# A change to a kernel

A Trainium2 kernel in Tile. Each change is traced through the code before it is run; then its result is given, and at the end why.

## The inputs

From the reference program:

~~~python
D_MODEL = 1024
BATCH = 1
SEQ = 512
DEPTH = 1
MEM_LEN = 256
ROPE_THETA = 10000.0
EPS = 1e-6
Q_BLOCK = 128
DSA_HEADS = 8
DSA_HEAD_DIM = 64
IDX_HEADS = 8
IDX_DIM = 64
TOPK_MAX = 256
MLA_HEADS = 8
MLA_NOPE = 64
MLA_ROPE = 32
MLA_QK = MLA_NOPE + MLA_ROPE
MLA_V = 64
MLA_Q_RANK = 256
MLA_KV_RANK = 128
MEM_HEADS = 4
MEM_HEAD_DIM = 64
N_GROUPS = 4
EXPERTS_PER_GROUP = 4
N_EXPERTS = N_GROUPS * EXPERTS_PER_GROUP
TOPK_IN_GROUP = 2
D_EXPERT = 256
DSA_WIDTH = DSA_HEADS * DSA_HEAD_DIM
MLA_WIDTH = MLA_HEADS * MLA_V
IN_SIZES = (DSA_WIDTH, DSA_HEAD_DIM, DSA_HEAD_DIM, IDX_HEADS * IDX_DIM, IDX_DIM, IDX_HEADS,
            MLA_Q_RANK, MLA_KV_RANK, MLA_ROPE, D_MODEL, D_MODEL)
IN_OFFSETS = tuple(int(v) for v in np.cumsum(IN_SIZES)[:-1])
N_IN = int(sum(IN_SIZES))
DEPTH_2 = 2
HEAD_DIM = 64
ROPE_DIM = HEAD_DIM // 4
ROPE_THETA_2 = 500000.0
FOX_HEADS = D_MODEL // (2 * HEAD_DIM)
NSA_HEADS = D_MODEL // (2 * HEAD_DIM)
NSA_KV_GROUPS = 2
CMP_BLOCK = 32
def setup_inputs(seed=0):
    out = dict(first_inputs(seed))
    for name, value in second_inputs(seed + 1).items():
        if name != "x":
            out[name + "_2"] = value
    return out
def setup_inputs(seed=0):
    import zlib
    import numpy as np
    out = dict(_drawn_inputs(seed))
    spreads = {}
    factors = {'dsa_q_norm_g': 8.0,
     'dsa_k_norm_g': 5.503,
     'mla_cq_norm_g': 7.129,
     'mla_ckv_norm_g': 7.236,
     'mla_q_norm_g': 8.0,
     'mla_k_norm_g': 7.876,
     'mem_x_norm_g': 5.473,
     'mem_q_norm_g': 7.843,
     'mem_k_norm_g': 8.0,
     'ev_cmp_pos_k_2': 200.0,
     'ev_cmp_pos_v_2': 78.064,
     'od_lambda_2': 8.0,
     'od_subln_g_2': 200.0,
     'moe_norm_g': 7.529,
     'moe_expert_bias': 8.0,
     'sandwich_g_2': 3.141,
     'mem_norm_g_2': 20.501}
    for name, (base, spread) in spreads.items():
        noise = np.random.default_rng([zlib.crc32(name.encode()), seed]).standard_normal(out[name].shape)
        drawn = base * np.exp(spread * noise) if base else spread * noise
        out[name] = __import__('jax').numpy.asarray(drawn.astype(out[name].dtype))
    for name, factor in factors.items():
        out[name] = (out[name] * factor).astype(out[name].dtype)
    return out
~~~

## The kernel

This version passes the check below. Parts that the changes do not touch are left out, as marked.

~~~python
import math
from contextlib import ExitStack
import numpy as np
import concourse.bass as bass
import concourse.tile as tile
from concourse import mybir
from concourse._compat import with_exitstack
F32 = mybir.dt.float32
F32R = mybir.dt.float32r
I32 = mybir.dt.int32
AF = mybir.ActivationFunctionType
OP = mybir.AluOpType
AX = mybir.AxisListType
PSUM = bass.MemoryType.PSUM
T = 512
D = 1024
EPS = 1e-6
NEG = -1e30
PICKED = -3e38
LAM_INIT = 0.8 - 0.6 * math.exp(-0.3)
FFN_GROUPS = (8, 8, 6)
NEXP = 16
SLOTS = 512
def kt(w):
    return w.reshape(w.shape[0] // 128, 128, w.shape[1]).transpose(1, 0, 2)
def ftile(w, j, n=1):
    p = kt(w)
    return np.concatenate([p[:, :, (j + i) * 128:(j + i + 1) * 128].reshape(128, -1) for i in range(n)], axis=1)
def kcols(w, k, groups):
    r = w[k * 128:(k + 1) * 128]
    return np.concatenate([r[:, a:b] for a, b in groups], axis=1)
IN1 = ((640, 1152), (1152, 1216), (512, 576), (576, 640), (1608, 1640), (1480, 1608), (1216, 1224))
IN2 = ((0, 512), (1224, 1480))
EV1 = ((0, 1024),)
EV2 = ((1024, 1536), (2056, 2312), (1536, 1544), (2824, 2848))
EV3 = ((1544, 2056), (2312, 2824))
def chunk_plan():
    p = []
    def add(key, cols, f):
        if isinstance(key[0], tuple):
            key = key[0] + key[1:]
        p.append((key, cols, f))
    def kouter(key, name, l, groups, ks=8):
        n = sum(b - a for a, b in groups)
        for k in range(ks):
            add((key, k), n, lambda a, k=k: kcols(a[name][l], k, groups))
    def tiles(key, name, l, j0, j1, per=1, off=0, k=8):
        for j in range(j0, j1, per):
            add((key, j), per * k * 128, lambda a, j=j: ftile(a[name][l][:, off:], j, per))
    def rows(key, names, l, n, per, cols):
        for c in range(n):
            def f(a, c=c):
                ws = [a[x][l] for x in names]
                w = np.concatenate(ws, axis=1)
                return kt(w)[:, c * per:(c + 1) * per].reshape(128, -1)
            add((key, c), per * cols, f)
    kouter('in1', 'w_in', 0, IN1)
    kouter('in2', 'w_in', 0, IN2)
    tiles('gd', 'w_in', 0, 0, 8, off=1640)
    tiles('gm', 'w_in', 0, 0, 8, off=2664)
    for k in range(2):
        add(('uq', k), 768, lambda a, k=k: kcols(a['mla_w_uq'][0], k, ((0, 768),)))
    def ukv(a):
        w = a['mla_w_ukv'][0].reshape(128, 8, 2, 64)
        return w.transpose(0, 2, 1, 3).reshape(128, 1024)
    add(('ukv', 0), 1024, ukv)
    def brd(a, j):
        w = a['w_branch_dsa'][0].reshape(2, 4, 64, D).transpose(1, 0, 2, 3).reshape(512, D)
        return ftile(w, j, 2)
    for j in range(0, 8, 2):
        add(('brd', j), 1024, lambda a, j=j: brd(a, j))
    rows('mkv', ('mem_w_kv',), 0, 4, 2, 512)
    tiles('brm', 'w_branch_mla', 0, 0, 8, per=2, k=4)
    tiles('wout', 'w_out', 0, 0, 8)
    rows('mq', ('mem_w_q',), 0, 2, 4, 256)
    tiles('mo', 'mem_w_o', 0, 0, 8, per=4, k=2)
    for e in range(NEXP + 1):
        if e < NEXP:
            for c in range(4):
                def gu(a, e=e, c=c):
                    w = np.concatenate([a['moe_w_gate'][0][e], a['moe_w_up'][0][e]], axis=1)
                    return kt(w)[:, 2 * c:2 * c + 2].reshape(128, 1024)
                add(('eg', e, c), 1024, gu)
        if e > 0:
            for c in range(2):
                add(('ed', e - 1, c), 1024, lambda a, e=e - 1, c=c: a['moe_w_down'][0][e][c * 128:(c + 1) * 128])
    kouter('ev1', 'ev_w_in_2', 0, EV1)
    kouter('ev2', 'ev_w_in_2', 0, EV2)
    kouter('ev3', 'ev_w_in_2', 0, EV3)
    for kvi, n in enumerate(('ev_cmp_w1_k_2', 'ev_cmp_w1_v_2')):
        for c in range(2):
            add(('cw1', kvi, c), 1024, lambda a, n=n, c=c: kt(a[n][0])[:, 8 * c:8 * c + 8].reshape(128, 1024))
    for l in range(2):
        if l == 0:
            tiles('evo', 'ev_w_out_2', 0, 0, 8)
        else:
            for r in range(3):
                kouter('od%d' % (r + 1), 'od_w_in_2', 0, ((1024 * r, 1024 * r + 1024),))
            tiles('odo', 'od_w_out_2', 0, 0, 8)
        rows(('kv2', l), ('ca_wk_2', 'ca_wv_2'), l, 4, 2, 512)
        rows(('cq2', l), ('ca_wq_2',), l, 2, 4, 256)
        tiles(('co2', l), 'ca_wo_2', l, 0, 8, per=4, k=2)
        f0 = 0
        for gi, nf in enumerate(FFN_GROUPS):
            for f in range(f0, f0 + nf):
                add(('fg', l, f), 1024, lambda a, l=l, f=f: ftile(a['ffn_wg_2'][l], f))
                add(('fu', l, f), 1024, lambda a, l=l, f=f: ftile(a['ffn_wu_2'][l], f))
            for j in range(8):
                add(('fd', l, gi, j), nf * 128,
                    lambda a, l=l, j=j, f0=f0, nf=nf: ftile(a['ffn_wd_2'][l][f0 * 128:(f0 + nf) * 128], j))
            f0 += nf
    return p
WHOLE = ('cw1',)
PCOL = {}
CMOE = {}
EVC = {}
BROW = {}
CST = {}
def layout_sizes():
    o = 0
    for n, w in (('g_attn', 8), ('g_memx', 8), ('g_mem', 8), ('g_moe', 8), ('g_cq', 2), ('g_ckv', 1),
                 ('sand', 96), ('g_mem2', 16), ('subln', 1)):
        PCOL[n] = (o, w)
        o += w
    PCOL['_'] = o
    o = 0
    for n, w in (('dsa_q', 64), ('dsa_k', 64), ('mla_q', 96), ('mla_k', 96), ('mem_q', 64), ('mem_k', 64)):
        BROW[n] = (o, w)
        o += w
    BROW['_'] = o
    o = 0
    for n, w in (('ident', 128), ('mask', 512), ('freq', 40)):
        CST[n] = (o, w)
        o += w
    CST['_'] = o
    o = 0
    for n, w in (('before', 128), ('ones', 128), ('iota', 16), ('base', 16), ('bias', 16), ('tok', 4)):
        CMOE[n] = (o, w)
        o += w
    CMOE['_'] = o
    o = 0
    for n, w in (('upto', 128), ('cmask', 128), ('pos', 32), ('w2k', 128), ('w2v', 64), ('fb', 8)):
        EVC[n] = (o, w)
        o += w
    EVC['_'] = o
layout_sizes()
def pack(a):
    a = {k: np.asarray(v) for k, v in a.items()}
    out = {}
    plan = chunk_plan()
    out['wall'] = np.concatenate([np.ascontiguousarray(f(a), dtype=np.float32).reshape(-1) for _, _, f in plan])
    x = a['x'][0]
    out['xT'] = np.ascontiguousarray(kt(x.T))
    out['xtok'] = np.ascontiguousarray(kt(x))
    for n, m in (('mem', a['mem'][0]), ('mem2', a['mem_2'][0])):
        out[n + 'T'] = np.ascontiguousarray(kt(m.T))
        out[n + 'tok'] = np.ascontiguousarray(kt(m))
    out['pos'] = np.ascontiguousarray(np.concatenate(
        [a['positions'][0].reshape(4, 128).T, a['positions_2'][0].reshape(4, 128).T], axis=1))
    def col(v):
        return v.reshape(-1, 128).T
    pc = [col(a['attn_norm_g'][0]), col(a['mem_x_norm_g'][0]), col(a['mem_norm_g'][0]), col(a['moe_norm_g'][0]),
          col(a['mla_cq_norm_g'][0]), col(a['mla_ckv_norm_g'][0]),
          col(a['sandwich_g_2'].reshape(-1)), col(a['mem_norm_g_2'].reshape(-1)), col(a['od_subln_g_2'][0])]
    out['pcol'] = np.ascontiguousarray(np.concatenate(pc, axis=1))
    out['brow'] = np.concatenate([a[n][0].reshape(-1) for n in (
        'dsa_q_norm_g', 'dsa_k_norm_g', 'mla_q_norm_g', 'mla_k_norm_g', 'mem_q_norm_g', 'mem_k_norm_g')])
    f1 = np.power(np.float64(10000.0), -(np.arange(32, dtype=np.float32) / np.float32(32)).astype(np.float64))
    f2 = np.power(np.float64(500000.0), -(np.arange(0, 16, 2, dtype=np.float32) / np.float32(16)).astype(np.float64))
    freq = np.concatenate([f1, f2]).astype(np.float32)
    i = np.arange(128)
    tri = np.where(i[None, :] <= i[:, None], 0.0, NEG).astype(np.float32)
    cst = [np.eye(128, dtype=np.float32), np.zeros((128, 384), np.float32), tri,
           np.broadcast_to(freq[None], (128, 40))]
    def row(v):
        return np.broadcast_to(np.asarray(v, np.float32)[None], (128, len(v)))
    out['cmoe'] = np.ascontiguousarray(np.concatenate([
        (i[:, None] < i[None, :]).astype(np.float32), np.ones((128, 128), np.float32), row(np.arange(16) - 64),
        row(np.arange(16) * SLOTS), row(a['moe_expert_bias'][0]), (i[:, None] + 128 * np.arange(4)).astype(np.float32)],
        axis=1))
    out['gmoe'] = np.ascontiguousarray(a['moe_norm_g'][0])
    out['wr'] = np.ascontiguousarray(kt(np.concatenate([a['moe_w_group'][0], a['moe_w_expert'][0]], axis=1)))
    q = i[:, None, None] + 128 * np.arange(4)[None, :, None]
    c = np.arange(32)[None, None, :]
    cmask = np.where((c < 31) & (16 * c + 31 <= q), 0.0, NEG).astype(np.float32).reshape(128, 128)
    w2k = a['ev_cmp_w2_k_2'][0]
    out['evc'] = np.ascontiguousarray(np.concatenate([
        (i[:, None] <= i[None, :]).astype(np.float32), cmask,
        a['ev_cmp_pos_k_2'][0].reshape(16, 128).T, a['ev_cmp_pos_v_2'][0].reshape(16, 128).T,
        w2k, w2k, a['ev_cmp_w2_v_2'][0], row(a['ev_fox_fbias_2'][0])], axis=1))
    out['lam'] = np.ascontiguousarray(a['od_lambda_2'][0].reshape(-1))
    tab = np.zeros((NEXP * SLOTS, 4), np.int32)
    tab[:, 1] = T + np.arange(NEXP * SLOTS) % 128
    out['table'] = tab.view(np.float32)
    out['cst'] = np.ascontiguousarray(np.concatenate(cst, axis=1).astype(np.float32))
    return out
@with_exitstack
def body(ctx: ExitStack, tc: tile.TileContext, io, dbg=None):
    nc = tc.nc
    V, A, G, PE, SP = nc.vector, nc.scalar, nc.gpsimd, nc.tensor, nc.sync
    big = ctx.enter_context(tc.tile_pool(name="big", bufs=16))
    pt = ctx.enter_context(tc.tile_pool(name="pt", bufs=21))
    wpool = ctx.enter_context(tc.tile_pool(name="wp", bufs=4))
    small = ctx.enter_context(tc.tile_pool(name="small", bufs=1))
    const = ctx.enter_context(tc.tile_pool(name="const", bufs=1))
    dram = ctx.enter_context(tc.tile_pool(name="dram", bufs=1, space=bass.MemoryType.DRAM))
    psum = ctx.enter_context(tc.tile_pool(name="ps", bufs=8, space=PSUM))
    ctx.enter_context(tc.manual_schedule())
    def q4(name, shape=(128, 2048), dt=F32):
        return big.tile(list(shape), dt, name=name, tag="q4")
    def tl(name, shape=(128, 512), dt=F32):
        return pt.tile(list(shape), dt, name=name, tag="t")
    def sm(name, n, dt=F32):
        assert n <= 64
        return small.tile([128, n], dt, name=name, tag="s" if n <= 8 else "m", bufs=32 if n <= 8 else 7)
    def bank(shape=(128, 512), dt=F32):
        return psum.tile(list(shape), dt, name="bank", tag="b")
    def f32(ap):
        return ap.bitcast(F32)
    def drain(gen):
        for _ in gen or ():
            pass
    def dbg_stop(name):
        if dbg is None or dbg.get('stop') != name:
            return False
        for j in range(8):
            SP.dma_start(io['out_0'][:, j], X(j))
        return True
    cst = const.tile([128, CST['_']], F32, name="cst")
    pcol = const.tile([128, PCOL['_']], F32, name="pcol")
    brow = const.tile([128, BROW['_']], F32, name="brow")
    posi = const.tile([128, 8], I32, name="posi")
    ones = const.tile([128, 1], F32, name="ones")
    def cs(n):
        o, w = CST[n]
        return cst[:, o:o + w]
    def pc(n, i=0):
        o, _ = PCOL[n]
        return pcol[:, o + i:o + i + 1]
    def br(n):
        o, w = BROW[n]
        return brow[:, o:o + w]
    ident = cs('ident')
    identr = const.tile([128, 128], F32R, name="identr")
    def mask(qt):
        m = cs('mask')
        return m[:, 384 - 128 * qt:512]
    plan = chunk_plan()
    offs = np.cumsum([0] + [128 * c for _, c, _ in plan])
    AHEAD, SPLIT = 2, 1
    ws = {'dma': 0, 'split': 0, 'pos': 0}
    raws, his, los = {}, {}, {}
    def w_dma(i):
        key, c, _ = plan[i]
        raws[i] = wpool.tile([128, c], F32, name="wraw", tag="raw", bufs=3)
        src = bass.AP(tensor=io['wall'].tensor, offset=io['wall'].offset + int(offs[i]), ap=[[c, 128], [1, c]])
        SP.dma_start(raws[i], src)
    def w_split(i):
        c = plan[i][1]
        his[i] = wpool.tile([128, c], F32R, name="whi", tag="hi", bufs=2)
        A.activation(his[i], raws[i], AF.Copy)
        los[i] = wpool.tile([128, c], F32R, name="wlo", tag="lo", bufs=2)
        V.tensor_sub(los[i], raws.pop(i), f32(his[i]))
    def prefetch(upto):
        while ws['dma'] < min(upto, len(plan)):
            w_dma(ws['dma'])
            ws['dma'] += 1
    def weight(*key):
        i = ws['pos']
        assert plan[i][0] == key, (plan[i][0], key)
        ws['pos'] += 1
        prefetch(i + AHEAD + 1)
        while ws['split'] < min(i + SPLIT + 1, len(plan)):
            if plan[ws['split']][0][0] not in WHOLE:
                w_split(ws['split'])
            ws['split'] += 1
        return his.pop(i), los.pop(i)
    def weight_raw(*key):
        i = ws['pos']
        assert plan[i][0] == key and key[0] in WHOLE, (plan[i][0], key)
        ws['pos'] += 1
        prefetch(i + AHEAD + 1)
        ws['split'] = max(ws['split'], i + 1)
        return raws.pop(i)
    state = {'act': None}
    def lnexp():
        if state['act'] != 'lnexp':
            A.preload_act_table_set('natural_log_exp_and_others')
            state['act'] = 'lnexp'
    def tables(name):
        state['act'] = name
    def rstd(ss, n, dim, eps=EPS):
        lnexp()
        v = sm("rv", n)
        V.tensor_scalar(v, ss, 1.0 / dim, eps, op0=OP.mult, op1=OP.add)
        y = sm("ry", n)
        A.activation(y, v, AF.Ln)
        A.activation(y, y, AF.Exp, scale=-0.5)
        u = sm("ru", n)
        V.tensor_mul(u, y, y)
        V.scalar_tensor_tensor(u, u, -0.5, v, op0=OP.mult, op1=OP.mult)
        r = sm("rr", n)
        V.scalar_tensor_tensor(r, u, 1.5, y, op0=OP.add, op1=OP.mult)
        return r
    def bcast_rows(r, n=4):
        b = bank()
        for i in range(n):
            PE.transpose(b[:, i * 128:(i + 1) * 128], r[:, i:i + 1].to_broadcast([128, 128]), ident)
        R = tl("R")
        A.activation(R[:, :n * 128], b[:, :n * 128], AF.Copy)
        return R
    def mm3(out, sh, sl, mh, ml, start, stop):
        PE.matmul(out, sh, mh, start=start, stop=False)
        PE.matmul(out, sh, ml, start=False, stop=False)
        PE.matmul(out, sl, mh, start=False, stop=stop)
    def split_to(hi, lo, src, scale=None):
        if scale is None:
            A.activation(hi, src, AF.Copy)
            V.tensor_sub(lo, src, f32(hi))
        else:
            A.activation(hi, src, AF.Copy, scale=scale)
            V.scalar_tensor_tensor(lo, src, scale, f32(hi), op0=OP.mult, op1=OP.subtract)
    def proj_tok(keys, groups, HH, HL, evac, ntt=4, nk=8, per=1, ncols=None, hook=None):
        banks = {(tt, g): bank() for tt in range(ntt) for g in range(len(groups))}
        for k in range(nk):
            if k % per == 0:
                wh, wl = weight(*keys[k // per])
            o = (k % per) * (ncols or 0)
            for tt in range(ntt):
                sh, sl = HH(k)[:, tt * 128:(tt + 1) * 128], HL(k)[:, tt * 128:(tt + 1) * 128]
                for g, (c, n) in enumerate(groups):
                    PE.matmul(banks[tt, g][:, :n], sh, wh[:, o + c:o + c + n], start=(k == 0), stop=False)
                    PE.matmul(banks[tt, g][:, :n], sh, wl[:, o + c:o + c + n], start=False, stop=False)
                for g, (c, n) in enumerate(groups):
                    PE.matmul(banks[tt, g][:, :n], sl, wh[:, o + c:o + c + n], start=False, stop=(k == nk - 1))
                if k == nk - 1:
                    if tt == 0:
                        drain(hook)
                    evac(tt, [banks[tt, g][:, :n] for g, (c, n) in enumerate(groups)])
            if hook is not None:
                next(hook, None)
    def proj_feat(out, wh, wl, HH, HL, nk=8, cols=slice(None), w0=0, start=True, stop=True):
        for k in range(nk):
            o = w0 + k * 128
            mm3(out, wh[:, o:o + 128], wl[:, o:o + 128], HH(k)[:, cols], HL(k)[:, cols],
                start and k == 0, stop and k == nk - 1)
    def attention(units, la=3):
        n = len(units)
        for s in range(n + la + 4):
            u = s - la - 3
            if 0 <= u < n:
                for f in units[u].get('after', ()):
                    f()
            u = s - la - 1
            if 0 <= u < n:
                U = units[u]
                w = U['w']
                V.tensor_sub(U['ptl'], U['tb'][:, :w].rearrange("p (a b) -> p a b", b=128), f32(U['pth']))
                U['tb'] = None
            u = s - la
            if 0 <= u < n:
                U = units[u]
                w = U['w']
                tb = bank()
                for j in range(w // 128):
                    PE.transpose(tb[:, j * 128:(j + 1) * 128], U['p'][:, j * 128:(j + 1) * 128], ident)
                U['pth'], U['ptl'] = U['dest']()
                A.activation(U['pth'], tb[:, :w].rearrange("p (a b) -> p a b", b=128), AF.Copy)
                U['tb'] = tb
                U['p'] = None
            u = s - 1
            if 0 <= u < n:
                U = units[u]
                U['norm'](U)
            for i in (range(3) if s == 0 else (s + 2,)):
                if i < n:
                    for f in units[i].get('pre', ()):
                        f()
            if s < n:
                U = units[s]
                w = U['w']
                U['st'] = sm("st", 8)
                for m, key in enumerate(('s', 's2')):
                    if key not in U:
                        continue
                    b = bank()
                    ops = U[key]()
                    for i, (l, r) in enumerate(ops):
                        PE.matmul(b[:, :w], l, r, start=(i == 0), stop=(i == len(ops) - 1))
                    p = U['p2' if m else 'p'] = tl("p")
                    mx, l = U['st'][:, 2 * m:2 * m + 1], U['st'][:, 2 * m + 1:2 * m + 2]
                    V.tensor_tensor_reduce(p[:, :w], b[:, :w], U['mask'](), -U['scale'], 3e38, OP.add, OP.min, mx)
                    A.activation(p[:, :w], p[:, :w], AF.Exp, bias=mx, scale=-1.0, accum_out=l)
            yield
    def pt_tiles(H, shape):
        if 'pt' not in H:
            H['pt'] = [q4("pt", shape, F32R) for _ in range(2)]
        return H['pt']
    def softmax_norm(U):
        st, w = U['st'], U['w']
        V.reciprocal(st[:, 4:5], st[:, 1:2])
        G.tensor_scalar(U['p'][:, :w], U['p'][:, :w], st[:, 4:5], 0.0, op0=OP.mult, op1=OP.add)
    def causal_dest(PTh, PTl, qt):
        a = 128 * qt
        e = a + 384 * qt + 128
        def v(t):
            if qt == 0:
                return t[:, None, a:a + 128]
            return bass.AP(tensor=t.tensor, offset=t.offset + a, ap=[list(t.ap[0]), [384, qt + 1], [1, 128]])
        return v(PTh), v(PTl)
    def pv_causal(b, Vh, Vl, PTh, PTl, first, last):
        for kb in range(4):
            n = 512 - 128 * kb
            mh, ml = PTh[:, 512 * kb:512 * kb + n], PTl[:, 512 * kb:512 * kb + n]
            mm3(b[:, 128 * kb:], Vh(kb), Vl(kb), mh, ml, first and kb == 0, last and kb == 3)
    SP.dma_start(pcol, io['pcol'])
    x0 = [q4("x0", (128, 4, 512)) for _ in range(2)]
    for k in range(8):
        SP.dma_start(x0[k // 4][:, k % 4], io['xT'][:, k])
        if k < 3:
            prefetch(k + 1)
    SP.dma_start(cst, io['cst'])
    A.activation(identr, ident, AF.Copy)
    SP.dma_start(posi, io['pos'])
    xt = [q4("xt", (128, 2, 1024)) for _ in range(2)]
    for i in range(2):
        SP.dma_start(xt[i], io['xtok'][:, 2 * i:2 * i + 2])
    b0 = io['brow']
    SP.dma_start(brow, bass.AP(tensor=b0.tensor, offset=b0.offset, ap=[[0, 128], [1, BROW['_']]]))
    lnexp()
    V.memset(ones, 1.0)
    def new_h():
        HH = [q4("hh", (128, 4, 512), F32R) for _ in range(2)]
        HL = [q4("hl", (128, 4, 512), F32R) for _ in range(2)]
        return (lambda k: HH[k // 4][:, k % 4]), (lambda k: HL[k // 4][:, k % 4])
    HH, HL = new_h()
    w_split(0)
    ws['split'] = 1
    for k in range(8):
        split_to(HH(k), HL(k), x0[k // 4][:, k % 4], pc('g_attn', k))
    def tok_rstd(xt, n, name):
        ssx = sm("ssx", n)
        scr = q4("scr", (128, 1024))
        for tt in range(n):
            A.activation(scr, xt(tt), AF.Square, accum_out=ssx[:, tt:tt + 1])
        return rstd(ssx, n, D)
    def sincos(ang, nfree, phase, out):
        kk = tl("kk", (128, 256))
        w = kk[:, :nfree]
        V.tensor_scalar(w, ang, 1.0 / (2 * math.pi), phase / (2 * math.pi), op0=OP.mult, op1=OP.add)
        V.tensor_scalar(w, w, 12582912.0, None, op0=OP.add)
        V.tensor_scalar(w, w, -12582912.0, None, op0=OP.add)
        c1 = 6.28125
        c2 = float(np.float32(np.floor((2 * math.pi - c1) * 2 ** 22) / 2 ** 22))
        c3 = 2 * math.pi - c1 - c2
        V.scalar_tensor_tensor(out, w, -c1, ang, op0=OP.mult, op1=OP.add)
        V.scalar_tensor_tensor(out, w, -c2, out, op0=OP.mult, op1=OP.add)
        V.scalar_tensor_tensor(out, w, -c3, out, op0=OP.mult, op1=OP.add)
        lim = 3.1415925
        if phase:
            V.tensor_scalar(out, out, phase, lim, op0=OP.add, op1=OP.min)
        else:
# ... lines 463 to 465 left out
    def swap_halves(dst, src, S, half, nh):
        V.tensor_mul(dst[..., :half], src[..., half:2 * half], S[..., :half])
        V.tensor_mul(dst[..., half:2 * half], src[..., :half], S[..., half:])
    cos2 = const.tile([128, 4, 16], F32, name="cos2")
    sin2 = const.tile([128, 4, 16], F32, name="sin2")
    tabs = {}
    r1 = {}
    def prelude():
# ... lines 474 to 500 left out
        for n in ('dsa_q', 'dsa_k'):
            g = br(n)
            CS = tl("CS" + n, (128, 4, 128))
            C, S = CS[:, :, :64], CS[:, :, 64:]
# ... lines 505 to 508 left out
        for n in ('mla_q', 'mla_k'):
            g = br(n)
            CS = tl("CS" + n, (128, 4, 128))
            C, S = CS[:, :, :96], CS[:, :, 96:]
# ... lines 513 to 524 left out
    IK, DK, DV, KPE, CKV, IW = (slice(a, b) for a, b in
                                ((0, 64), (64, 128), (128, 192), (192, 224), (224, 352), (352, 360)))
    def ev1(tt, bs):
        r = r1['r'][:, tt:tt + 1]
        A.activation(qi[:, tt], bs[0], AF.Copy, scale=r)
        V.tensor_scalar(g2[:, tt], bs[1], r, None, op0=OP.mult)
# ... lines 531 to 538 left out
    def rope64(t, tt, C, S, nh, bc):
        a = tl("ra", (128, nh, 64))
        Cb = C[:, tt, None, :].to_broadcast([128, nh, 64]) if bc else C
        Sb = S[:, tt, None, :].to_broadcast([128, nh, 64]) if bc else S
        G.tensor_mul(a, t, Cb)
        b = tl("rb", (128, nh, 64))
        swap_halves(b, t, Sb, 32, nh)
        V.tensor_add(t, a, b)
    def ev2(tt, bs):
        A.activation(qa[:, tt], bs[0], AF.Copy, scale=r1[:, tt:tt + 1])
        V.tensor_scalar(cq[tt], bs[1], r1[:, tt:tt + 1], None, op0=OP.mult)
    def key_stack(src, K, nt=4):
        kd = tl("kd", (128, nt, 128))
        G.tensor_scalar(kd[:, :, :64], src, 1.0, 0.0, op0=OP.mult, op1=OP.add)
        G.tensor_scalar(kd[:, :, 64:], src, 1.0, 0.0, op0=OP.mult, op1=OP.add)
        b = bank()
        for tt in range(nt):
            PE.transpose(b[:, tt * 128:(tt + 1) * 128], kd[:, tt], ident)
        split_to(K[0], K[1], b[:, :nt * 128])
    def query_stack(Q, src, n):
        qs = tl("qs", (128, n, 128), F32R)
        A.activation(qs[:, :, :64], src, AF.Copy)
        V.tensor_sub(qs[:, :, 64:], src, f32(qs[:, :, :64]))
        b = bank()
        for i in range(n):
            PE.transpose(b.bitcast(F32R)[:, i * 128:(i + 1) * 128], qs[:, i], identr)
        A.activation(Q, b[:, :n * 128], AF.Copy)
    KI = [tl("ki1", dt=F32R), tl("ki2", dt=F32R)]
    KA = [tl("ka1", dt=F32R), tl("ka2", dt=F32R)]
# ... lines 568 to 599 left out
    VA = [va[:, 0], va[:, 1]]
# ... lines 601 to 620 left out
    def latents():
        CQ = q4("cqT", (128, 4, 512), F32R)
        CK = [tl("ckT", dt=F32R) for _ in range(2)]
# ... lines 624 to 633 left out
    def index_scores():
        groups = [(t, hg) for t in (1, 2, 3) for hg in range(2)]
        Qs = {}
        def prep(i):
            t, hg = groups[i]
            Qs[i] = tl("qit", (128, 4, 128), F32R)
            query_stack(Qs[i].rearrange("p a b -> p (a b)"),
                        qi[:, t, hg * 256:(hg + 1) * 256].rearrange("p (h d) -> p h d", d=64), 4)
        prep(0)
        for i, (t, hg) in enumerate(groups):
# ... lines 644 to 648 left out
            Q = Qs.pop(i)
# ... lines 650 to 663 left out
    def topk_rounds(qt):
        w = 128 * (qt + 1)
        s_ = sc[qt]
        for i in range(16):
            m8 = sm("m8", 8)
            V.max(m8, s_[:, :w])
            V.match_replace(s_[:, :w], m8, s_[:, :w], PICKED)
            if i == 15:
                V.tensor_scalar(s_[:, :w], s_[:, :w], -2e38, NEG, op0=OP.is_gt, op1=OP.mult)
            yield
# ... lines 674 to 692 left out
    OA = [q4("oa", (128, 4, 512), F32R) for _ in range(2)]
    def dsa_units():
        us = []
        for qt in range(4):
            ob = {}
            for hg in range(2):
                Q = {}
                def prep(qt=qt, hg=hg, Q=Q):
                    Q['t'] = tl("qt", (128, 4, 128), F32R)
                    query_stack(Q['t'].rearrange("p a b -> p (a b)"),
                                qa[:, qt, hg * 256:(hg + 1) * 256].rearrange("p (h d) -> p h d", d=64), 4)
                def pv(qt=qt, hg=hg, Q=Q, ob=ob):
                    if hg == 0:
                        ob['b'] = bank()
                    b = ob['b']
                    sl = slice(0, 128) if hg == 0 else slice(64, 192)
                    for kb in range(qt + 1):
                        mm3(b, VA[0][:, kb, sl], VA[1][:, kb, sl], Q['pt'][0][:, kb], Q['pt'][1][:, kb],
                            hg == 0 and kb == 0, hg == 1 and kb == qt)
                    if hg == 1:
                        bv = b.rearrange("p (h q) -> p h q", q=128)
                        o = [OA[i][:, :, qt * 128:(qt + 1) * 128] for i in range(2)]
                        split_to(o[0], o[1], bv)
# ... lines 716 to 727 left out
    def chain(*gens):
        for g in gens:
            yield from g
# ... lines 731 to 746 left out
    CQ, CK = latents()
    mq = [q4("mq", (128, 4, 4, 96)) for _ in range(2)]
    mk = [q4("mk", (128, 4, 4, 96)) for _ in range(2)]
    VM = [q4("vm", (128, 4, 512), F32R) for _ in range(2)]
    def evk(tt, bs):
        for a in range(2):
            A.activation(mk[a][:, tt, :, :64], bs[0][:, a * 256:(a + 1) * 256].rearrange("p (h d) -> p h d", d=64),
                         AF.Copy)
            G.tensor_copy(mk[a][:, tt, :, 64:], kpe[:, tt, None, :].to_broadcast([128, 4, 32]))
        split_to(VM[0][:, tt], VM[1][:, tt], bs[1])
    def evq(tt, bs):
        A.activation(mq[0][:, tt].rearrange("p h d -> p (h d)"), bs[0], AF.Copy)
        V.tensor_copy(mq[1][:, tt].rearrange("p h d -> p (h d)"), bs[1])
# ... lines 760 to 762 left out
    def mla_norm(a):
# ... lines 764 to 774 left out
        for tt in range(4):
            for i, (t, n) in enumerate(((mq[a], 'mla_q'), (mk[a], 'mla_k'))):
                C, S = tabs[n]
# ... lines 778 to 784 left out
    def branch_dsa():
        for j in range(8):
            if j % 2 == 0:
                wh, wl = weight('brd', j)
            b = bank()
            proj_feat(b, wh, wl, lambda k: OA[0][:, k], lambda k: OA[1][:, k], nk=4, w0=(j % 2) * 512)
            g = gates['gd', j]
            V.scalar_tensor_tensor(g, g, 1.0, b, op0=OP.add, op1=OP.mult)
            yield
# ... lines 794 to 798 left out
    OB = [q4("ob", (128, 4, 512), F32R) for _ in range(2)]
    def head_units(nh, prep, s_ops, pv, scale, norm=softmax_norm):
        us = []
        for h in range(nh):
            H = {}
            def pre(h=h, H=H):
                prep(h, H)
# ... lines 806 to 816 left out
    def mla_prep(h, H):
        for n, src in (('q', mq), ('k', mk)):
            b = bank()
            for tt in range(4):
                PE.transpose(b[:96, tt * 128:(tt + 1) * 128], src[h // 4][:, tt, h % 4], ident)
            H[n] = [tl("m" + n, dt=F32R) for _ in range(2)]
            split_to(H[n][0][:96], H[n][1][:96], b[:96])
    def mla_s(h, H, qt, w):
        q = [t[:96, qt * 128:(qt + 1) * 128] for t in H['q']]
        k = [t[:96, :w] for t in H['k']]
        return [(q[0], k[0]), (q[0], k[1]), (q[1], k[0])]
    def mla_pv(h, H):
        b = bank()
        c = (h // 2) * 128
        pv_causal(b, lambda kb: VM[0][:, kb, c:c + 128], lambda kb: VM[1][:, kb, c:c + 128],
                  H['pt'][0], H['pt'][1], True, True)
        p = slice((h % 2) * 64, (h % 2) * 64 + 64)
        split_to(OB[0][p, h // 2], OB[1][p, h // 2], b[p])
# ... lines 835 to 858 left out
        def ev(tt, bs):
            A.activation(kk[:, tt], bs[0][:, :256], AF.Copy, scale=r[:, tt:tt + 1])
            v = bs[0][:, 256:].rearrange("p (a b d) -> p a b d", a=2, b=2)
            d = [vp[:, i, tt].rearrange("p a (c d) -> p a c d", d=64)[:, :, 0:3:2] for i in range(2)]
            for a in range(2):
                split_to(d[0][:, a], d[1][:, a], v[:, a], r[:, tt:tt + 1])
# ... lines 865 to 874 left out
    def head_norm(t, n, g):
        ss = sm("hn", 4 * n)
        for tt in range(n):
            s_ = tl("sqh", (128, 4, 64))
            A.activation(s_, t[:, tt].rearrange("p (h d) -> p h d", d=64), AF.Square)
            V.tensor_reduce(ss[:, 4 * tt:4 * tt + 4], s_, axis=AX.X, op=OP.add)
        r = rstd(ss, 4 * n, 64)
        for tt in range(n):
            x = t[:, tt].rearrange("p (h d) -> p h d", d=64)
            V.tensor_mul(x, x, r[:, 4 * tt:4 * tt + 4, None].to_broadcast([128, 4, 64]))
            G.tensor_mul(x, x, br(g)[:, None, :].to_broadcast([128, 4, 64]))
    mkv = mem_kv('mem', [('mkv', c) for c in range(4)], lambda k: pc('g_mem', k), 'mem_k')
    drain(mkv)
    MH, ML = new_h()
# ... lines 889 to 901 left out
    def X(j):
        return xs[j // 4][:, j % 4]
    class Stat:
        def __init__(self):
            self.acc = None
        def add(self, src):
            if self.acc is None:
                self.acc = tl("acc")
                A.activation(self.acc, src, AF.Square)
            else:
                s_ = tl("sqs")
                A.activation(s_, src, AF.Square)
                G.tensor_add(self.acc, self.acc, s_)
        def rstd(self):
            b = bank()
            for tt in range(4):
                PE.matmul(b[:, tt:tt + 1], self.acc[:, tt * 128:(tt + 1) * 128], ones, start=True, stop=True)
            s_ = sm("ssb", 4)
            V.tensor_copy(s_, b[:, :4])
            return rstd(s_, 4, D)
# ... lines 922 to 937 left out
    H = new_h()
# ... lines 939 to 941 left out
    def cross_attention(name, qkeys, okey, H, st, qnorm, gain, Hn, each=None, finish=None):
        qc = q4("qc", (128, 4, 256))
        rr = {}
        def ev(tt, bs):
            if tt == 0:
                rr['r'] = st.rstd()
            A.activation(qc[:, tt], bs[0], AF.Copy, scale=rr['r'][:, tt:tt + 1])
# ... lines 949 to 952 left out
        OC = q4("oc", (128, 2, 2, 512), F32R)
        us = []
        ob = {}
        for h in range(4):
            S = {}
            def pre(h=h, S=S):
                S['q'] = tl("qt", (128, 4, 128), F32R)
                query_stack(S['q'].rearrange("p a b -> p (a b)"), qc[:, :, h * 64:(h + 1) * 64], 4)
            def pv(h=h, S=S):
                i, odd = h // 2, h % 2
                if not odd:
                    ob['b'] = bank()
                b = ob['b']
                sl = slice(64, 192) if odd else slice(0, 128)
                for kb in range(2):
                    mm3(b, vp[:, 0, kb, i, sl], vp[:, 1, kb, i, sl], S['pt'][0][:, kb], S['pt'][1][:, kb],
                        odd == 0 and kb == 0, odd == 1 and kb == 1)
                if odd:
                    split_to(OC[:, 0, i], OC[:, 1, i], b)
# ... lines 972 to 982 left out
        OH, OL = (lambda k: OC[:, 0, k]), (lambda k: OC[:, 1, k])
# ... lines 984 to 990 left out
    def mc(n):
        o, w = CMOE[n]
        return cm[:, o:o + w]
# ... lines 994 to 996 left out
    hx = dram.tile([T, D], F32, name="hx")
    yx = dram.tile([T + 128, D], F32, name="yx")
    table = dram.tile([NEXP * SLOTS, 4], F32, name="table")
# ... lines 1000 to 1024 left out
    L = tl("L", (128, 4, 20))
# ... lines 1026 to 1028 left out
    def b3(ap, n):
        return ap[:, :, None].to_broadcast([128, ap.shape[1], n])
    def rowc(n, k=4):
        return mc(n)[:, None, :].to_broadcast([128, k, mc(n).shape[1]])
    def red(out, src, op):
        V.tensor_reduce(out, src, axis=AX.X, op=op)
    def first_of(eq, out, low, width):
        t = tl("fo", (128, 4, width))
        V.tensor_mul(t, eq, mc('iota')[:, None, :width].to_broadcast([128, 4, width]))
        red(low, t, OP.min)
        V.tensor_tensor(out, mc('iota')[:, None, :width].to_broadcast([128, 4, width]), b3(low, width),
                        op=OP.is_equal)
    def tile3(name, w):
        return tl(name, (128, 4, w))
# ... lines 1043 to 1069 left out
    for c in range(2):
        red(mx, s16, OP.max)
        o1 = tile3("o1", 16)
        V.tensor_tensor(o1, s16, b3(mx, 16), op=OP.is_equal)
        lo = sm("lo", 4)
        first_of(o1, o1, lo, 16)
        if c == 0:
            V.scalar_tensor_tensor(s16, o1, NEG, s16, op0=OP.mult, op1=OP.add)
# ... lines 1078 to 1083 left out
    M = tl("M", (128, 4, 16), F32R)
# ... lines 1085 to 1088 left out
    before, allones = tri[:, 0], tri[:, 1]
# ... lines 1090 to 1101 left out
    slot = sm("slot", 8)
# ... lines 1103 to 1130 left out
    def load_slots(j):
        s_ = tl("slots", (128, NEXP, 4))
        SP.dma_start(s_, table.rearrange("(e j p) w -> j p e w", j=SLOTS // 128, p=128)[j])
        return s_
    def expert_parts(sl, wfun):
        S = {}
        def gather(e):
            S[e] = {}
            g = S[e]['g'] = q4("gath", (128, D))
            G.indirect_dma_start(out=g, out_offset=None, in_=hx,
                                 in_offset=bass.IndirectOffsetOnAxis(ap=sl[:, e, 0:1].bitcast(I32), axis=0))
        def turn(e):
            h = S[e]['h'] = q4("ht", (128, 2, 8, 128), F32R)
            g = S[e].pop('g')
            for i in range(2):
                b = bank()
                for k in range(4):
                    PE.transpose(b[:, k * 128:(k + 1) * 128], g[:, (4 * i + k) * 128:(4 * i + k + 1) * 128], ident)
                split_to(h[:, 0, 4 * i:4 * i + 4], h[:, 1, 4 * i:4 * i + 4], b.rearrange("p (k t) -> p k t", t=128))
# ... lines 1150 to 1199 left out
    def weight_again(*key):
        i = where[key]
        c = plan[i][1]
        raw = q4("wraw", (128, c))
        SP.dma_start(raw, bass.AP(tensor=io['wall'].tensor, offset=io['wall'].offset + int(offs[i]),
                                  ap=[[c, 128], [1, c]]))
        hi, lo = q4("whi", (128, c), F32R), q4("wlo", (128, c), F32R)
        split_to(hi, lo, raw)
        return hi, lo
    n_most = nc.values_load(mosti[0:1, 0:1], min_val=0, max_val=2 * T)
    with tc.If(n_most > 128):
# ... lines 1211 to 1216 left out
    H = new_h()
# ... lines 1218 to 1227 left out
    def sand(l, i, j):
        return pc('sand', (6 * l + i) * 8 + j)
    def rope16(x, tt, nh):
        v = x[:, :, :16]
        C = cos2[:, tt, None, :].to_broadcast([128, nh, 16])
        S = sin2[:, tt, None, :].to_broadcast([128, nh, 16])
        b = tl("rb2", (128, nh, 16))
        swap_halves(b, v, S, 8, nh)
        G.tensor_mul(v, v, C)
        V.tensor_add(v, v, b)
    def heads(t):
        return t.rearrange("p (h d) -> p h d", d=64)
    def guarded_norm(U):
        st, w = U['st'], U['w']
        G.tensor_scalar(st[:, 1:2], st[:, 1:2], 1e-30, 0.0, op0=OP.max, op1=OP.add)
        V.reciprocal(st[:, 4:5], st[:, 1:2])
        G.tensor_scalar(U['p'][:, :w], U['p'][:, :w], st[:, 4:5], U.get('gate', 0.0), op0=OP.mult,
                        op1=OP.mult if 'gate' in U else OP.add)
    def out_to_y(key, OH, OL, nk, per):
        y = [q4("y", (128, 4, 512)) for _ in range(2)]
        st = Stat()
        for j in range(8):
            if j % per == 0:
                wh, wl = weight(*key, j)
            b = bank()
            proj_feat(b, wh, wl, OH, OL, nk=nk, w0=(j % per) * nk * 128)
            A.activation(y[j // 4][:, j % 4], b, AF.Copy)
            st.add(b)
        return y, st
    def sandwich(y, st, l, i, nxt):
        R = bcast_rows(st.rstd())
        st2 = Stat()
        H = new_h() if nxt is not None else None
# ... lines 1261 to 1270 left out
    xspill = dram.tile([128, 8, 512], F32, name="xspill")
    def spill():
        for i in range(2):
            SP.dma_start(xspill[:, 4 * i:4 * i + 4], xs[i])
    def unspill():
        for i in range(2):
            xs[i] = q4("x", (128, 4, 512))
            SP.dma_start(xs[i], xspill[:, 4 * i:4 * i + 4])
    def even_attention(H, st):
        rr = {}
        def rcol(tt):
            return rr['r'][:, tt:tt + 1]
        fq = q4("fq", (128, 4, 512))
        fk = q4("fk", (128, 4, 512))
        def e1(tt, bs):
            if tt == 0:
                A.activation(fq[:, tt], bs[0], AF.Copy)
                V.tensor_copy(fk[:, tt], bs[1])
                rr['r'] = st.rstd()
                G.tensor_scalar(fq[:, tt], fq[:, tt], rcol(tt), 0.0, op0=OP.mult, op1=OP.add)
                V.tensor_scalar(fk[:, tt], fk[:, tt], rcol(tt), None, op0=OP.mult)
                return
            A.activation(fq[:, tt], bs[0], AF.Copy, scale=rcol(tt))
            V.tensor_scalar(fk[:, tt], bs[1], rcol(tt), None, op0=OP.mult)
# ... lines 1295 to 1297 left out
        def ec(n):
            o, w = EVC[n]
            return c2[:, o:o + w]
        cmpx = [tl("cmpx", (128, 4, 128)) for _ in range(2)]
        fg = tl("fg", (128, 4, 32))
        FV = [q4("fv", (128, 4, 512), F32R) for _ in range(2)]
        def e2(tt, bs):
            split_to(FV[0][:, tt], FV[1][:, tt], bs[0], rcol(tt))
            for a in range(2):
                V.tensor_scalar(cmpx[a][:, tt], bs[1][:, a * 128:(a + 1) * 128], rcol(tt), None, op0=OP.mult)
            V.tensor_scalar(fg[:, tt], bs[1][:, 256:], rcol(tt), None, op0=OP.mult)
        proj_tok([('ev2', k) for k in range(8)], ((0, 512), (512, 288)), H[0], H[1], e2)
        dqk = q4("dqk", (128, 2, 2, 512), F32R)
        DQ, DK = dqk[:, 0], dqk[:, 1]
# ... lines 1312 to 1350 left out
        def e3(tt, bs):
            A.activation(nq[:, tt], bs[0], AF.Copy, scale=rcol(tt))
            V.tensor_scalar(kvt[:, tt].rearrange("p a c -> p (a c)"), bs[1], rcol(tt), None, op0=OP.mult)
        gates = tl("gates", (128, 4, 24))
        def between():
            for tt in range(4):
                rope16(heads(cmpx[0][:, tt]), tt, 2)
            A.activation(gates, fg[:, :, 8:], AF.Exp, scale=-1.0)
            V.tensor_scalar(gates, gates, 1.0, None, op0=OP.add)
            V.reciprocal(gates, gates)
            yield
        proj_tok([('ev3', k) for k in range(8)], ((0, 512), (512, 512)), H[0], H[1], e3, hook=between())
        drain(decay())
        OF = [q4("of", (128, 4, 512), F32R) for _ in range(2)]
        ON = {}
        def fox_prep(h, S):
            S['q'] = tl("qt", (128, 4, 128), F32R)
            query_stack(S['q'].rearrange("p a b -> p (a b)"), fq[:, :, h * 64:(h + 1) * 64], 4)
            S['k'] = [tl("k1", dt=F32R), tl("k2", dt=F32R)]
            key_stack(fk[:, :, h * 64:(h + 1) * 64], S['k'])
        def fox_s(h, S, qt, w):
            p = slice(32 * (h % 4), 32 * (h % 4) + 4)
            return [(S['q'][:, qt], S['k'][0][:, :w]), (S['q'][:, qt], S['k'][1][:, :w]),
                    (DQ[p, h // 4, qt * 128:(qt + 1) * 128], DK[p, h // 4, :w])]
        ob = {}
        def fox_pv(h, S):
            b = bank()
            c = (h // 2) * 128
            pv_causal(b, lambda kb: FV[0][:, kb, c:c + 128], lambda kb: FV[1][:, kb, c:c + 128],
                      S['pt'][0], S['pt'][1], True, True)
            p = slice((h % 2) * 64, (h % 2) * 64 + 64)
            split_to(OF[0][p, h // 2], OF[1][p, h // 2], b[p])
        KS, NV = {}, {}
        def nsa_keys():
            for tt in range(4):
                rope16(heads(nq[:, tt]), tt, 8)
                yield
                for a in (0, 2):
                    rope16(heads(kvt[:, tt, a]), tt, 2)
                yield
            for n, a in (('s', 0), ('w', 2)):
                KS[n] = q4("ks" + n, (128, 2, 2, 512), F32R)
                for g in range(2):
                    key_stack(kvt[:, :, a, g * 64:(g + 1) * 64], (KS[n][:, g, 0], KS[n][:, g, 1]))
                    yield
        def nsa_values():
            for n, a in (('s', 1), ('w', 3)):
                nv = q4("nv", (128, 2, 4, 2, 2, 64), F32R)
                NV[n] = [nv[:, i].rearrange("p k g c d -> p k g (c d)") for i in range(2)]
                s = kvt[:, :, a].rearrange("p t (g d) -> p t g d", d=64)
                for c in range(2):
                    A.activation(nv[:, 0, :, :, c], s, AF.Copy)
                    V.tensor_sub(nv[:, 1, :, :, c], s, f32(nv[:, 0, :, :, c]))
                    yield
        CM = {}
# ... lines 1406 to 1455 left out
        def nsa_units():
            us = []
            for h in range(8):
                g = h // 4
                S = {}
                def pre(h=h, g=g, S=S):
                    S['q'] = tl("qt", (128, 4, 128), F32R)
                    query_stack(S['q'].rearrange("p a b -> p (a b)"), nq[:, :, h * 64:(h + 1) * 64], 4)
# ... lines 1464 to 1477 left out
                def cmp_norm(h=h, S=S):
                    z, m = S['z'], S['m']
                    V.tensor_reduce(m[:, 4:8], z, axis=AX.X, op=OP.add)
                    V.tensor_scalar(m[:, 4:8], m[:, 4:8], 1e-30, None, op0=OP.max)
                    V.reciprocal(m[:, 4:8], m[:, 4:8])
                    V.tensor_mul(m[:, 4:8], m[:, 4:8], gates[:, :, 3 * h])
                    G.tensor_mul(z, z, b3(m[:, 4:8], 32))
                def cmp_turn(S=S):
                    b = bank()
                    for qt in range(4):
                        PE.transpose(b[:32, qt * 128:(qt + 1) * 128], S['z'][:, qt], ident)
                    S['c'] = [tl("pc", dt=F32R) for _ in range(2)]
                    split_to(S['c'][0][:32], S['c'][1][:32], b[:32])
                def pv(n, h=h, g=g, S=S):
                    if n == 's':
                        S['b'] = bank()
                    b = S['b']
                    pt_ = S[n]['pt']
                    pv_causal(b, lambda kb: NV[n][0][:, kb, g], lambda kb: NV[n][1][:, kb, g], pt_[0], pt_[1],
                              n == 's', False)
                    if n == 'w':
                        c = S['c']
                        mm3(b, CM['v'][0][:32, g], CM['v'][1][:32, g], c[0][:32], c[1][:32], False, True)
                        p = slice((h % 2) * 64, (h % 2) * 64 + 64)
                        split_to(ON['h'][p, h // 2], ON['l'][p, h // 2], b[p])
# ... lines 1503 to 1534 left out
    def odd_attention(H, st):
        rr = {}
        def rcol(tt):
            return rr['r'][:, tt:tt + 1]
        QD = [q4("qd", (128, 4, 512)) for _ in range(2)]
# ... lines 1540 to 1553 left out
        KD = [q4("kd", (128, 4, 512)) for _ in range(2)]
        def ropes(ts):
            for tt in range(4):
                for t in ts:
                    rope16(heads(t[:, tt]), tt, 8)
                yield
        def o2(tt, bs):
            for a in range(2):
                if a:
                    V.tensor_scalar(KD[a][:, tt], bs[a], rcol(tt), None, op0=OP.mult)
                else:
                    A.activation(KD[a][:, tt], bs[a], AF.Copy, scale=rcol(tt))
        proj_tok([('od2', k) for k in range(8)], ((0, 512), (512, 512)), H[0], H[1], o2, hook=ropes(QD))
        VD = [[q4("vd", (128, 4, 512), F32R) for _ in range(2)] for _ in range(2)]
        def o3(tt, bs):
            for a in range(2):
                split_to(VD[0][a][:, tt], VD[1][a][:, tt], bs[a], rcol(tt))
        lam = sm("lam", 4)
        def lambdas():
            lp = tl("lp", (128, 4, 64))
            a = io['lam']
            SP.dma_start(lp, bass.AP(tensor=a.tensor, offset=a.offset, ap=[[0, 128], [64, 4], [1, 64]]))
            t = tl("lpm", (128, 2, 64))
            V.tensor_mul(t, lp[:, 0:4:2], lp[:, 1:4:2])
            V.tensor_reduce(lam[:, :2], t, axis=AX.X, op=OP.add)
            lnexp()
            A.activation(lam[:, :2], lam[:, :2], AF.Exp)
            V.tensor_sub(lam[:, 2:3], lam[:, 1:2], lam[:, 0:1])
            V.tensor_scalar(lam[:, 3:4], lam[:, 2:3], -LAM_INIT, None, op0=OP.add)
            yield
        proj_tok([('od3', k) for k in range(8)], ((0, 512), (512, 512)), H[0], H[1], o3,
                 hook=chain(ropes(KD), lambdas()))
        OD = {}
        fin = {}
        def finish_half(a):
            ss, O = fin.pop(a)
            s_ = sm("sd", 16)
            V.tensor_copy(s_, ss[:, :16])
            r = rstd(s_, 16, 128)
            OD[a] = [q4("od", (128, 4, 512), F32R) for _ in range(2)]
            gcol = sm("gcol", 1)
            V.tensor_scalar(gcol, pc('subln'), 1.0 - LAM_INIT, None, op0=OP.mult)
            for h in range(4):
                R = bcast_rows(r[:, 4 * h:4 * h + 4])
                V.tensor_mul(O[:, h], O[:, h], R)
                split_to(OD[a][0][:, h], OD[a][1][:, h], O[:, h], gcol)
        def diff_norm(U):
            st, w = U['st'], U['w']
            G.tensor_scalar(st[:, 1:4:2], st[:, 1:4:2], 1e-30, 0.0, op0=OP.max, op1=OP.add)
            V.reciprocal(st[:, 4:6], st[:, 1:4:2])
            V.tensor_mul(st[:, 5:6], st[:, 5:6], lam[:, 3:4])
            G.tensor_scalar(U['p'][:, :w], U['p'][:, :w], st[:, 4:5], 0.0, op0=OP.mult, op1=OP.add)
            V.scalar_tensor_tensor(U['p'][:, :w], U['p2'][:, :w], st[:, 5:6], U['p'][:, :w], op0=OP.mult, op1=OP.add)
            U['p2'] = None
        def d_prep(h, S):
            a, c = h // 4, (h % 4) * 128
            S['q'], S['k'] = [], []
            for m in range(2):
                s = slice(c + 64 * m, c + 64 * m + 64)
                q = tl("qt", (128, 4, 128), F32R)
                query_stack(q.rearrange("p a b -> p (a b)"), QD[a][:, :, s], 4)
                k = [tl("k1", dt=F32R), tl("k2", dt=F32R)]
                key_stack(KD[a][:, :, s], k)
                S['q'].append(q)
                S['k'].append(k)
        def d_s(h, S, qt, w, m=0):
            return [(S['q'][m][:, qt], S['k'][m][i][:, :w]) for i in range(2)]
        def d_pv(h, S):
            a, c = h // 4, (h % 4) * 128
            b = bank()
            pv_causal(b, lambda kb: VD[0][a][:, kb, c:c + 128], lambda kb: VD[1][a][:, kb, c:c + 128],
                      S['pt'][0], S['pt'][1], True, True)
            if a not in fin:
                fin[a] = (bank(), q4("o", (128, 4, 512)))
# ... lines 1628 to 1641 left out
    def ffn(l, H, st):
        R = bcast_rows(st.rstd())
# ... lines 1644 to 1682 left out
    for l in range(2):
        spill()
        if l == 0:
            OH, OL = even_attention(H, st)
            y, st = out_to_y(('evo',), OH, OL, 8, 1)
        else:
            OH, OL = odd_attention(H, st)
# ... lines 1690 to 1704 left out
def build(arrays, outs, dbg=None):
    import concourse.bacc as bacc
    nc = bacc.Bacc("TRN2", target_bir_lowering=False, num_devices=1)
    io = {}
    for n, a in arrays.items():
        io[n] = nc.dram_tensor("in_" + n, a.shape, mybir.dt.from_np(a.dtype), kind="ExternalInput").ap()
    for n, s in outs.items():
        io[n] = nc.dram_tensor(n, s, F32, kind="ExternalOutput").ap()
    with tile.TileContext(nc) as tc:
        body(tc, io, dbg)
    return nc
def kernel(**inputs):
    from concourse.bass_utils import run_bass_kernel_spmd
    arrays = pack(inputs)
    nc = build(arrays, {'out_0': (128, 8, 512)})
    r = run_bass_kernel_spmd(nc, [{"in_" + n: a for n, a in arrays.items()}], core_ids=[0])
    o = np.asarray(r.results[0]['out_0'])
    return np.ascontiguousarray(o.transpose(2, 1, 0).reshape(1, T, D))
~~~

## The check

Each version is built for the chip and then run in the instruction-level simulator with its race detector on. The run must end, and the outputs must be finite and agree with the reference within bounds. A version can fail by a data race, a semaphore race, a deadlock, NaN or inf, wrong values, a read of memory that it has not written, or a refusal by the build. The simulator fills memory that was never written with NaN and refuses most reads of bytes that still belong to an earlier tile. Tile gives a tile its slot at its first write; tiles of one tag take their slots in the order in which the code first writes them, while other ready work may be reordered; a deadlock over slots is found when the kernel is built. The race detector takes semaphore waits and drains, with what follows from them, as order. Queue order serves between TensorE's matmuls and transposes, except in the row-tile case below; on another engine it does not order a compute instruction's write after an earlier compute instruction's read, whatever the distance. It also counts as data races, when nothing orders them, two engines on one PSUM bank and 32-partition quadrant, reads included; two matmuls from different row tiles of one tiling mode into one bank and quadrant; and two Pool instructions in which different Q7 cores both read or both write the same 16 partitions, the cores being counted from each operand's start partition. A wait on an engine's compute instruction covers its earlier compute instructions. Most reads of SBUF or PSUM bytes last written under another tensor's name are refused, padding included.

## Change 1, to the kernel above

~~~diff
--- before.py
+++ after.py
@@ -199,7 +199,7 @@
     nc = tc.nc
     V, A, G, PE, SP = nc.vector, nc.scalar, nc.gpsimd, nc.tensor, nc.sync
     big = ctx.enter_context(tc.tile_pool(name="big", bufs=16))
-    pt = ctx.enter_context(tc.tile_pool(name="pt", bufs=21))
+    pt = ctx.enter_context(tc.tile_pool(name="pt", bufs=22))
     wpool = ctx.enter_context(tc.tile_pool(name="wp", bufs=4))
     small = ctx.enter_context(tc.tile_pool(name="small", bufs=1))
     const = ctx.enter_context(tc.tile_pool(name="const", bufs=1))
@@ -252,7 +252,7 @@
     raws, his, los = {}, {}, {}
     def w_dma(i):
         key, c, _ = plan[i]
-        raws[i] = wpool.tile([128, c], F32, name="wraw", tag="raw", bufs=3)
+        raws[i] = wpool.tile([128, c], F32, name="wraw", tag="raw", bufs=2)
         src = bass.AP(tensor=io['wall'].tensor, offset=io['wall'].offset + int(offs[i]), ap=[[c, 128], [1, c]])
         SP.dma_start(raws[i], src)
     def w_split(i):
~~~

### Trace

1. Hunk 1: `pt` goes from `bufs=21` to `bufs=22`. It touches tag "t" of `tl()`, one more SBUF slot. Hunk 2: `w_dma` changes `tag="raw"` from `bufs=3` to `bufs=2`, so weight chunks rotate over two SBUF slots. No shape, index, PSUM bank or engine changes. Tags "hi" and "lo" keep `bufs=2`.

2. Space. The printed `tl` tiles are at most 512 words, such as `(128, 4, 128)`, so one more slot adds 2048 bytes per partition. The widest raw chunk is 1024 columns: `in1` has 512+64+64+64+32+128+8 = 872, `ev2` has 512+256+8+24 = 800, and `fd` has 8*128 = 1024. One slot less frees 4096 bytes. The net is 2048 bytes less, so no refusal for space follows.

3. Does a 22nd "t" slot break an ordering? It only delays each reuse by one allocation. A tile that found all 21 slots held may now take the 22nd. No requirement is added, so this closes.

4. Steady state of "raw". `weight()` runs `prefetch(i + AHEAD + 1)` with `AHEAD, SPLIT = 2, 1`, then splits up to `i + 1`. For i = 0, `prefetch(3)` finds `ws['dma']` = 3 if the prologue completed, then `w_split(1)` runs. For i = 1, chunk 3 is fetched, then chunk 2 is split. With two slots chunk 3 takes chunk 1's place, and chunk 1 was split in the i = 0 call. For i = 10, chunk 12 takes chunk 10's place, which was split in the i = 9 call. At the end, `min(upto, len(plan))` stops the fetches. Ordinary chunks that follow ordinary chunks therefore fit two slots: i+1 unsplit and i+2 arriving.

5. The prologue is different. `if k < 3: prefetch(k + 1)` writes raw 0 at k = 0, raw 1 at k = 1 and raw 2 at k = 2, all before `w_split(0)`. With three slots none waits. With two, raw 2 needs the slot of raw 0, whose last readers are both in `w_split(0)`: `A.activation(his[i], raws[i], AF.Copy)` and `V.tensor_sub(los[i], raws.pop(i), f32(his[i]))`. Can those readers run while raw 2's DMA waits?

6. The SP stream is `pcol`, x0 k=0, raw 0, x0 k=1, raw 1, x0 k=2, raw 2, x0 k=3..7, then `SP.dma_start(cst, io['cst'])`. The body is under `tc.manual_schedule()`, and the order as written puts `cst` behind raw 2. The ACT stream has `A.activation(identr, ident, AF.Copy)` first, where `ident` is a slice of `cst`. Then comes `lnexp()`, and only later the activation of `w_split(0)`. The Trainium skill's PSUM page states that ScalarE's queue is strict FIFO, so the later activation cannot pass a blocked `identr` copy.

7. This makes a cycle: raw 2's DMA waits for raw 0's release; the release waits for `w_split(0)` on ACT and its subtract on VectorE; ACT waits on `identr`; `identr` waits on `cst`; and `cst` stands behind raw 2's DMA on SP. VectorE can do `V.memset(ones, 1.0)` but its subtract needs `his[0]`. Nothing in the loop releases the slot.

8. Could reordering dissolve it? If the scheduler moved the x0 and `cst` DMAs ahead of raw 2, `identr` and then `w_split(0)` would run. That depends on freedom which a manual schedule is meant to remove; the hand-staged `attention` loop and the interleaved prefetches also rely on written order. The printed code does not fix this property of the builder, so some doubt remains.

9. The unsplit chunks. At `weight_raw('cw1', 0, 0)`, index i, raw i+1 already holds the other slot and `prefetch(i + 3)` fetches i+2. Its slot is raw i's own, while `return raws.pop(i)` hands that tile to readers issued afterwards. This is a second acquisition written before its release. SP alone would wait here, and whether another engine then needs SP lies in `compress`, which is left out. It is met later than step 7.

10. Data hazards. A reused raw slot waits for ACT and VectorE readers through Tile's release, so two slots cause a wait and not an overwrite. No race, NaN or stale read arises from the smaller count.

11. Weighing. The extra "t" slot is harmless and space shrinks. The deciding fault is the prologue's third prefetch before `w_split(0)`, closed into a cycle by `cst` and `identr`. It comes first and holds on every schedule that keeps written order per engine. The forecast is a slot deadlock, found when the kernel is built.

Verdict before the run: it deadlocks (chance of passing: 17 in 100).

### Result

The version deadlocked.

~~~text
DeadlockException: Deadlock detected!
Tile wraw_93 (needed by I-94, InstDMACopy from kernel.py::257) is waiting for a slot of tag 'raw' of pool 'wp' (bufs=2); all of that tag's slots are held by wraw_87, wraw_90.
If the tiles on a line above must be live at the same time, raise bufs= for their tag or give some of them another tag.
  line 1719, in kernel: nc = build(arrays, {'out_0': (128, 8, 512)})
  line 1713, in build: with tile.TileContext(nc) as tc:
~~~

## Trying a fix

Steps 5 to 7 found it: `wraw_93`, needed by I-94, is chunk 2, and `wraw_87` and `wraw_90` are chunks 0 and 1 in tag 'raw' (bufs=2). The repair tried here is to place each fetch after its slot's readers, also in `weight` and, from step 9, likely `weight_raw`.

~~~diff
--- before.py
+++ after.py
@@ -270,9 +270,10 @@
         assert plan[i][0] == key, (plan[i][0], key)
         ws['pos'] += 1
-        prefetch(i + AHEAD + 1)
+        prefetch(i + AHEAD)
         while ws['split'] < min(i + SPLIT + 1, len(plan)):
             if plan[ws['split']][0][0] not in WHOLE:
                 w_split(ws['split'])
             ws['split'] += 1
+        prefetch(i + AHEAD + 1)
         return his.pop(i), los.pop(i)
     def weight_raw(*key):
@@ -280,5 +281,5 @@
         assert plan[i][0] == key and key[0] in WHOLE, (plan[i][0], key)
         ws['pos'] += 1
-        prefetch(i + AHEAD + 1)
+        prefetch(i + 1)
         ws['split'] = max(ws['split'], i + 1)
         return raws.pop(i)
@@ -418,5 +419,5 @@
     for k in range(8):
         SP.dma_start(x0[k // 4][:, k % 4], io['xT'][:, k])
-        if k < 3:
+        if k < 2:
             prefetch(k + 1)
     SP.dma_start(cst, io['cst'])
~~~

Chunk 2 is now fetched in the first `weight` call, after `w_split(0)`. Every later split chunk is fetched after the split of the chunk two before it. The `cw1` chunks are fetched in pairs, so both may be held unread; the next pair waits for them. The remaining risks are left-out readers that keep more than two `cw1` chunks, a left-out `prefetch` call, and the space taken by the 22nd "t" slot, which the narrower raw ring should cover. A pass is likely. Chance of passing: 85 in 100.

The patched version passed the check.

The run confirms that both changed counts can stand (not run on a chip). This cures the fault, giving up prefetch before the third and fourth `cw1` chunks and `evo` 0. The `weight` and `weight_raw` hunks were not tested alone; the latter guesses at left-out readers. "Every later split chunk" is false for `evo` 0 and 1, which follow unsplit `cw1` chunks. "fetched in pairs" is false: each is fetched in a separate call.

## Why change 1 failed

The deciding rule, from the code and the build's message, is that a fetch which finds its tag full waits for the last reader of one of the tiles that hold the tag's slots, and that under a manual schedule this closes a cycle when the readers of all of them are written later and wait on something behind the fetch on its queue. Before the change three slots held the three prologue chunks, so no fetch waited. With two slots the patched version changes the order: the third fetch is written after `w_split(0)`.

On a chip. The build stops while the instructions are being ordered, so no program exists and nothing reaches a chip.

The trace in hindsight. The forecast was right. Step 5 decided it by counting three prefetches before `w_split(0)`, and steps 6 and 7 closed the cycle. The sums 872 and 800, the net saving of 2048 bytes and the slot reuse at i = 0, 1 and 10 recount correctly.

Step 8 left open whether reordering could free the slot; the result settles that it did not. Step 9 rested partly on `compress`, which is left out, and no run tested its wait: the patched version has `prefetch(i + 1)` in `weight_raw`, so no `cw1` call fetches a chunk later than the one it returns.

To carry over. When a change lowers `bufs` of a prefetched tag under a manual schedule, count the tiles written in the prologue before the last reader of the oldest one is written, as well as those live in the steady loop. If the prologue needs more, follow what stands behind the waiting DMA on its queue.
